# A change to a kernel

A Trainium2 kernel in Tile. Each change is traced through the code before it is run; then its result is given, and at the end why.

## The inputs

From the reference program:

~~~python
D_MODEL = 1024
BATCH = 1
SEQ = 1024
DEPTH = 1
DEC_BATCH = 8
DEC_SEQ = 4
PAST_LEN = 512
PAGE_SIZE = 128
MIX_WIDTH = D_MODEL
ATTN_WIDTH = MIX_WIDTH // 2
SSM_WIDTH = MIX_WIDTH - ATTN_WIDTH
HEAD_DIM = 64
N_HEADS = ATTN_WIDTH // HEAD_DIM
SSM_GROUP = 16
N_GROUPS = SSM_WIDTH // SSM_GROUP
STATE_DIM = 64
D_FF = 4 * D_MODEL
PLE_DIM = 256
Q_BLOCK = 128
IN_WIDTH = 3 * ATTN_WIDTH + N_HEADS + SSM_WIDTH
ALPHA = (2.0 * DEPTH) ** 0.25
BETA = (8.0 * DEPTH) ** -0.25
LN_EPS = 1e-5
FGATE_BIAS = 3.0
DT_MIN = 1e-3
DT_MAX = 1e-1
NEG_INF = -1e30
kernel_name = "fox_s5_parallel_heads_deepnorm_step"
~~~

The reference program's inputs, by name, type and shape:

~~~text
x_prompt: float32 [1, 1024, 1024]
x_sample: float32 [8, 4, 1024]
cache_k: float32 [1, 40, 128, 8, 64]
cache_v: float32 [1, 40, 128, 8, 64]
cache_logf: float32 [1, 40, 128, 8]
state_re: float32 [1, 8, 32, 64]
state_im: float32 [1, 8, 32, 64]
page_table: int32 [8, 4]
p_prompt: float32 [1, 1, 1024, 256]
p_sample: float32 [1, 8, 4, 256]
ln_in_g: float32 [1024]
ln_in_b: float32 [1024]
w_in: float32 [1, 1024, 2056]
b_f: float32 [1, 8]
lam_re: float32 [1, 32, 64]
lam_im: float32 [1, 32, 64]
log_dt: float32 [1, 32]
b_re: float32 [1, 32, 64, 16]
b_im: float32 [1, 32, 64, 16]
c_re: float32 [1, 32, 16, 64]
c_im: float32 [1, 32, 16, 64]
d_skip: float32 [1, 32, 16]
w_glu: float32 [1, 512, 512]
b_glu: float32 [1, 512]
w_out: float32 [1, 1024, 1024]
ln1_g: float32 [1, 1024]
ln1_b: float32 [1, 1024]
w_up: float32 [1, 1024, 4096]
w_down: float32 [1, 4096, 1024]
w_pe: float32 [1, 256, 1024]
w_pg: float32 [1, 1024, 1024]
b_pg: float32 [1, 1024]
ln2_g: float32 [1, 1024]
ln2_b: float32 [1, 1024]
~~~

## The kernel

This version passes the check below. Parts that the changes do not touch are left out, as marked.

~~~python
from contextlib import ExitStack
import numpy as np
import concourse.bass as bass
import concourse.tile as tile
from concourse import mybir
F32 = mybir.dt.float32
F32R = mybir.dt.float32r
I32 = mybir.dt.int32
U32 = mybir.dt.uint32
AF = mybir.ActivationFunctionType
ALU = mybir.AluOpType
AX = mybir.AxisListType
PSUM = bass.MemoryType.PSUM
DRAM = bass.MemoryType.DRAM
D = 1024
T = 1024
NS = 32
NT = T + NS
KD = D // 128
CH = NT // 3
HN = NT // 2
PC = NT // 4
H = 8
HD = 64
AW = 512
L = 8
NC = T // L
CB = NC + 8
NG = 32
GH = 16
FF = 4096
ALPHA = float(2.0 ** 0.25)
EPS = 1e-5
NEG = -1e30
TWO_PI = 6.283185307179586
MAGIC = 12582912.0
# ... lines 37 to 60 left out
def fox_s5_step(tc, a, o):
    nc = tc.nc
    V, S, G, PE, SY = nc.vector, nc.scalar, nc.gpsimd, nc.tensor, nc.sync
    ctx = ExitStack()
    def pool(name, bufs=1, stack=ctx, side="left", space=None):
        if space is DRAM:
            return stack.enter_context(tc.tile_pool(name=name, bufs=bufs, space=space))
        kw = {} if space is None else {"space": space}
        return stack.enter_context(tc.tile_pool(name=name, bufs=bufs, side=side, reuse_waits="tile", **kw))
    def tt(e, out, x, y, op):
        e.tensor_tensor(out, x, y, op=op)
    def ts(e, out, x, s1, op0, s2=None, op1=None):
        if op1 is None:
            e.tensor_scalar(out, x, s1, None, op0=op0)
        else:
            e.tensor_scalar(out, x, s1, s2, op0=op0, op1=op1)
    def stt(out, x, s, y, op0, op1):
        V.scalar_tensor_tensor(out=out, in0=x, scalar=s, in1=y, op0=op0, op1=op1)
    def f(x):
        return x.bitcast(F32)
    MUL, ADD, SUB, MAX, MIN = ALU.mult, ALU.add, ALU.subtract, ALU.max, ALU.min
# ... lines 82 to 85 left out
    def psum(name, **bufs):
        if cur:
            cur["ctx"].close()
        cur["ctx"] = ExitStack()
        cur["pool"] = pool(name, stack=cur["ctx"], space=PSUM)
        cur["bufs"] = bufs
    def bank2(name, tag="w"):
        return cur["pool"].tile([128, 2, 512], F32, tag=tag, name=name, bufs=cur["bufs"][tag])
    def bank(name="x", tag="b"):
        return cur["pool"].tile([128, 512], F32, tag=tag, name=name, bufs=cur["bufs"][tag])
    psum("psA", w=2, b=2, f=2)
    cst = cp.tile([128, OM], F32, name="cst")
    ident = cst[:, IDENT:IDENT + 128]
    hd = dp.tile([NT, D], F32, name="hd")
    qd = dp.tile([2, AW, NT], F32, name="qd")
    kkd = dp.tile([2, AW, NT], F32, name="kkd")
    vd = dp.tile([NT, AW], F32, name="vd")
    mixd = dp.tile([D, NT], F32, name="mixd")
    ud = dp.tile([4, 128, L * CB], F32, name="ud")
    yd = dp.tile([4, 128, L * CB], F32, name="yd")
    kd = dp.tile([NG, GH, 128], F32, name="kd")
    rld = dp.tile([H, T], F32, name="rld")
    mxd = dp.tile([H, 2, 8, 128], F32, name="mxd")
    cad = dp.tile([H, 10, T], F32, name="cad")
    pfd = dp.tile([8, H, 512], F32, name="pfd")
    lfd = dp.tile([8, H, 4], F32, name="lfd")
    w_in = a["w_in"][0]
    tiles = [(i * 128, 128) for i in range(8)] + [(T, NS)]
    mh = cp.tile([128, 1], F32, name="mh")
    V.memset(mh, -0.5)
    def tok_rows(prompt, sample, t0, r):
        return prompt[t0:t0 + r] if t0 < T else sample
    x_p, x_s = a["x_prompt"][0], a["x_sample"].rearrange("b t d -> (b t) d")
    def col128(vec, n, name, p=cp):
        t = p.tile([128, n], F32, name=name)
        SY.dma_start(out=t, in_=vec.rearrange("(k p) -> p k", p=128))
        return t
    def bcast(vec, name, p):
        t = p.tile([128, D], F32, name=name)
        SY.dma_start(out=t, in_=vec.rearrange("(o d) -> o d", o=1).broadcast_to([128, D]))
        return t
    def load_w(ap, nk=8, hi_eng=None):
        raw = wp.tile([128, nk, 128], F32, tag="raw", name="raw", bufs=2)
        SY.dma_start(out=raw, in_=ap.rearrange("(k p) c -> p k c", p=128))
        hi = wp.tile([128, nk, 128], F32R, tag="whi", name="whi", bufs=2)
        lo = wp.tile([128, nk, 128], F32R, tag="wlo", name="wlo", bufs=2)
        S.copy(hi, raw)
        tt(V, lo, raw, f(hi), SUB)
        return hi, lo
    def mm3(outs, w, x, nk):
        whi, wlo = w
        xhi, xlo = x
        for out, c0, n in outs:
            for k in range(nk):
                for i, (wt, xt) in enumerate(((whi, xhi), (whi, xlo), (wlo, xhi))):
                    PE.matmul(out, lhsT=wt[:, k], rhs=xt[:, k, c0:c0 + n],
                              start=(k == 0 and i == 0), stop=(k == nk - 1 and i == 2))
    def dense(w, x, nk, n=CH, last=CH):
        p2, p1 = bank2("mm2"), bank("mm1")
        mm3([(p2[:, 0, :n], 0, n), (p2[:, 1, :n], n, n), (p1[:, :last], 2 * n, last)], w, x, nk)
        return p2[:, :, :n], p1[:, :last]
    def ln_norm(p, halves, r):
        st = p.tile([128, 2, 6], F32, tag="lnst", name="st", bufs=3)
        for j, x in enumerate(halves):
            V.bn_stats(out=st[:r, j, :], in_=x)
        mv = p.tile([128, 2], F32, tag="lnmv", name="mv", bufs=3)
        V.bn_aggr(out=mv[:r], in_=st[:r])
        rs = p.tile([128, 1], F32, tag="lnrs", name="rs", bufs=3)
        ts(V, rs[:r], mv[:r, 1:2], EPS, ADD)
        tt(G, rs[:r], rs[:r], mh[:r], ALU.pow)
        nb = p.tile([128, 1], F32, tag="lnnb", name="nb", bufs=3)
        stt(nb[:r], mv[:r, 0:1], -1.0, rs[:r], MUL, MUL)
        return nb, rs
    hctx = ExitStack()
    hp = pool("hT", stack=hctx)
    hhi = hp.tile([128, KD, NT], F32R, name="hhi")
    hlo = hp.tile([128, KD, NT], F32R, name="hlo")
    with ExitStack() as st0:
        lp = pool("ln0", stack=st0, side="right")
        def load_x(i):
            t0, r = tiles[i]
            xt = lp.tile([128, D], F32, tag="x", name="xt", bufs=3)
            SY.dma_start(out=xt[:r], in_=tok_rows(x_p, x_s, t0, r))
            return xt
        xts = [load_x(0)]
        SY.dma_start(out=ident, in_=a["consts"][:, IDENT:IDENT + 128])
        g_b = bcast(a["ln_in_g"], "lng", lp)
        b_b = bcast(a["ln_in_b"], "lnb", lp)
        wvh = lp.tile([128, KD, AW], F32R, name="wvh")
        wvl = lp.tile([128, KD, AW], F32R, name="wvl")
        for k in range(0, KD, 2):
            raw = wp.tile([128, 2, AW], F32, tag="raw", name="rawv", bufs=2)
# ... lines 178 to 182 left out
        for i, (t0, r) in enumerate(tiles):
            xt = xts[i] if i < 3 else load_x(i)
            nb, rs = ln_norm(lp, [xt[:r, :512], xt[:r, 512:]], r)
            ht = lp.tile([128, D], F32, tag="h", name="ht", bufs=2)
# ... lines 187 to 200 left out
            vs = lp.tile([128, AW], F32, tag="v", name="vs", bufs=2)
# ... lines 202 to 204 left out
    SY.dma_start(out=cst[:, TRI:OM], in_=a["consts"][:, TRI:OM])
# ... lines 206 to 213 left out
    with ExitStack() as st1:
        sc = pool("ssmc", stack=st1)
        sp = pool("ssm", 1, stack=st1, side="right")
        NP2 = 2 * HD
        def bc(x, shape, *axes):
            for ax in axes:
                x = x.unsqueeze(ax)
            return x.broadcast_to(shape)
        def small(name):
            return sc.tile([128, NG], F32, name=name)
        def flip(name="xps"):
            return bank(name, "f")
        lamt = sc.tile([64, 2, 64], F32, name="lamt")
# ... lines 227 to 231 left out
        lam = sc.tile([128, 2, NG], F32, name="lam")
# ... lines 233 to 235 left out
        SY.dma_start(out=ldt, in_=a["log_dt"].broadcast_to([128, NG]))
        def exp_acc(x, name):
            n, r, q = small(name + "n"), small(name + "r"), small(name + "q")
            ni = sc.tile([128, NG], I32, name=name + "i")
# ... lines 240 to 258 left out
        def wrap(x, name):
            n, r = small(name + "n"), small(name + "r")
            ts(V, n, x, 1.0 / TWO_PI, MUL, MAGIC, ADD)
            ts(V, n, n, MAGIC, SUB)
            stt(r, n, -C1, x, MUL, ADD)
            stt(r, n, -C2, r, MUL, ADD)
            stt(r, n, -C3, r, MUL, ADD)
            ts(V, r, r, 3.1415925, MIN, -3.1415925, MAX)
            return r
        hpi = sc.tile([128, 1], F32, name="hpi")
        V.memset(hpi, float(np.pi / 2))
        dt = exp_acc(ldt, "dt")
        th, mg = small("th"), small("mg")
# ... lines 272 to 276 left out
        S.activation(out=sn, in_=thr, func=AF.Sin)
        S.activation(out=cs, in_=thr, func=AF.Abs)
        S.activation(out=cs, in_=cs, func=AF.Sin, scale=-1.0, bias=hpi)
        pr = sc.tile([128, 9, NG], F32, name="pr")
        pi = sc.tile([128, 9, NG], F32, name="pi")
# ... lines 282 to 285 left out
        ta = sc.tile([128, 4, NG], F32, name="ta")
# ... lines 287 to 296 left out
        den, nr, cr_, ci_, tb = small("den"), small("nr"), small("cfr"), small("cfi"), small("tb")
# ... lines 298 to 311 left out
        bbr, bbi = (sc.tile(sh, F32, name=n) for n in ("bbr", "bbi"))
        bri = ep.tile([128, 2, NG, GH], F32, tag="e", name="bri")
        bre, bim = bri[:, 0], bri[:, 1]
        tc1 = ep.tile(sh, F32, tag="kt", name="tc1", bufs=1)
# ... lines 316 to 324 left out
        p1, p2 = (sc.tile([128, 9, NG], F32, name=n) for n in ("p1", "p2"))
        q1, q2 = (sc.tile([128, L, NG], F32, name=n) for n in ("q1", "q2"))
# ... lines 327 to 336 left out
        crr, cii = (sc.tile([128, NG, GH], F32, name=n) for n in ("crr", "cii"))
        for dst, nm in ((crr, "c_re"), (cii, "c_im")):
            ct = ep.tile([128, 4, 2, HD], F32, tag="e", name="ct")
# ... lines 340 to 345 left out
        h0 = sc.tile([128, 8, NG], F32, name="h0")
        h0w = sc.tile([128, 8, NG], F32, name="h0w")
        for dst, order in ((h0, ("state_re", "state_im")), (h0w, ("state_im", "state_re"))):
            t = ep.tile([128, 2, 2, HD], F32, tag="e", name="h0t")
# ... lines 350 to 355 left out
        fs = sc.tile([128, 8, NG], F32, name="fs")
        a4 = sc.tile([128, 2, NG], F32, name="a4")
# ... lines 358 to 364 left out
        hlast = sc.tile([128, NG], F32, name="hlast")
# ... lines 366 to 372 left out
        fr, fh, fl_ = (sc.tile([128, 16], F32, name=n) for n in ("fr", "fh_", "fl_"))
        fhr = sc.tile([128, 16], F32R, name="fhr")
        m8p = sc.tile([128, 16], F32, name="m8p")
# ... lines 376 to 384 left out
        def tables(m):
            tcos = sp.tile(sh, F32, tag="tcos", name="tcos")
            tsin = sp.tile(sh, F32, tag="tsin", name="tsin")
            q = slice(4 * m, 4 * m + 4)
            t1, t2 = (sp.tile(sh, F32, tag=n, name=n) for n in ("ra", "rb"))
            tt(V, t1, bc(fh[:, q], sh, 2), bc(iota, sh, 1), MUL)
            tt(V, t2, bc(fl_[:, q], sh, 2), bc(iota, sh, 1), MUL)
            n = sp.tile(sh, F32, tag="rc", name="rn")
# ... lines 393 to 402 left out
        dsk = sc.tile([128, 8], F32, name="dsk")
# ... lines 404 to 407 left out
        def operators(m):
            gs = slice(8 * m, 8 * m + 8)
            def outer(x, y, n):
                xb = x[:, gs].unsqueeze(2).broadcast_to([128, 8, n, GH])
                yb = y[:, :, gs].rearrange("p j g -> p g j").unsqueeze(3).broadcast_to([128, 8, n, GH])
                return xb, yb
            pt_ = sp.tile([128, 8, 9, GH], F32, tag="pts", name="pts", bufs=2)
            tmp = sp.tile([128, 8, 9, GH], F32, tag="cat", name="cat", bufs=1)
# ... lines 416 to 419 left out
            ab = sp.tile([128, 8, L, GH], F32, tag="ab", name="ab", bufs=1)
            abt = sp.tile([128, 8, L, GH], F32, tag="cat", name="abt", bufs=1)
# ... lines 422 to 424 left out
            q_ = sp.tile([128, 8, 128], F32, tag="qt", name="qt", bufs=2)
# ... lines 426 to 431 left out
            bs = sp.tile([128, 8, 32], F32, tag="bs", name="bs")
# ... lines 433 to 442 left out
            ks = sp.tile([128, 2, 128], F32, tag="ks", name="ks", bufs=1)
# ... lines 444 to 449 left out
            tp = sp.tile([128, 8, 128], F32, tag="toep", name="toep", bufs=2)
# ... lines 451 to 455 left out
        def chunks(w):
            for c in range(3):
                ps = bank("mmc", ptag[0])[:, :CH]
                mm3([(ps, c * CH, CH)], w, (hhi, hlo), KD)
                yield c, ps
        u_t = {}
        def project_u(m):
            w = load_w(w_in[:, 3 * AW + H + 128 * m:3 * AW + H + 128 * (m + 1)])
            us = sp.tile([128, L, CB], F32, tag="us", name="us", bufs=1)
# ... lines 465 to 473 left out
            ut = sp.tile([128, 8, CB], F32, tag="ut", name="ut", bufs=2)
# ... lines 475 to 478 left out
        def mixer(m):
            ut, q_, pt_, tp = u_t.pop(m), qt.pop(m), pts.pop(m), toep.pop(m)
            q4 = slice(4 * m, 4 * m + 4)
            xs = sp.tile([128, 4, 2, CB], F32, tag="xs", name="xs")
# ... lines 483 to 494 left out
            xa, xb, ra, rb = (sp.tile(sh, F32, tag=n, name=n) for n in ("xa", "xb", "ra", "rb"))
# ... lines 496 to 501 left out
            rm = sp.tile(sh, F32, tag="rc", name="rm")
# ... lines 503 to 509 left out
            hs = sp.tile([128, 4, 2, NC + 1], F32, tag="hs", name="hs")
            G.memset(hs[:, :, :, 0:1], 0.0)
            ha, hb = (sp.tile(sh, F32, tag=n, name=n) for n in ("ra", "rb"))
            ra, rb = (sp.tile(sh, F32, tag=n, name=n) for n in ("rc", "rd"))
# ... lines 514 to 525 left out
            yg = sp.tile([128, 8, CB], F32, tag="us", name="yg")
# ... lines 527 to 546 left out
        if True:
            rawf = sp.tile([128, KD, H], F32, tag="ra", name="rawf")
            SY.dma_start(out=rawf, in_=w_in[:, 3 * AW:3 * AW + H].rearrange("(k p) c -> p k c", p=128))
            wf = sp.tile([128, KD, 40], F32R, tag="xs", name="wf")
# ... lines 551 to 553 left out
            bf = sc.tile([8, 1], F32, name="bf")
            SY.dma_start(out=bf, in_=a["b_f"].rearrange("o h -> h o"))
            fx = ep.tile([8, 3, CH], F32, tag="e", name="fx")
# ... lines 557 to 568 left out
            A, B, C, Dd = (sp.tile([128, 72], F32, tag=t, name=n) for n, t in
# ... lines 570 to 585 left out
            lf = ep.tile([8, NT], F32, tag="e", name="lf")
# ... lines 587 to 597 left out
            one = sp.tile([8, T], F32, tag="qt", name="one", bufs=2)
            G.memset(one, 1.0)
            c_ = ep.tile([8, T], F32, tag="e", name="csum")
            V.tensor_tensor_scan(out=c_, data0=one, data1=lf[:, 0:T], initial=0.0, op0=MUL, op1=ADD)
            cx = ep.tile([128, T], F32R, tag="e", name="cx")
# ... lines 603 to 609 left out
        ks_t = cp.tile([128, 4, NS], F32, name="kst")
        qs_t = cp.tile([128, 4, NS], F32, name="qst")
        def project_k(m):
            w = load_w(w_in[:, AW + 128 * m:AW + 128 * (m + 1)])
            ke = ep.tile([128, NT], F32, tag="e", name="ke")
            for c, ps in chunks(w):
                cs_ = slice(c * CH, (c + 1) * CH)
                kh = ep.tile([128, CH], F32R, tag="eh", name="kh")
                kl = ep.tile([128, CH], F32R, tag="el", name="kl")
# ... lines 619 to 625 left out
            for u in range(3):
                kt = ep.tile([128, 4, 128], F32, tag="kt", name="kt", bufs=1)
# ... lines 628 to 638 left out
        def project_q(m):
            w = load_w(w_in[:, 128 * m:128 * (m + 1)])
            for c, ps in chunks(w):
                cs_ = slice(c * CH, (c + 1) * CH)
                qh = ep.tile([128, CH], F32R, tag="eh", name="qh")
                ql = ep.tile([128, CH], F32R, tag="el", name="ql")
                S.mul(qh, ps, -0.125)
                stt(ql, ps, -0.125, f(qh), MUL, SUB)
                SY.dma_start(out=qd[0, 128 * m:128 * m + 128, cs_], in_=f(qh))
                SY.dma_start(out=qd[1, 128 * m:128 * m + 128, cs_], in_=f(ql))
            tt(G, qs_t[:, m], f(qh[:, CH - NS:CH]), f(ql[:, CH - NS:CH]), ADD)
# ... lines 650 to 660 left out
        so = sc.tile([128, 3, 128], F32, name="so")
# ... lines 662 to 676 left out
    msk = ap_.tile([128, 512], F32, name="msk", bufs=1)
    G.memset(msk[:, 0:384], 0.0)
    G.tensor_copy(msk[:, 384:512], cst[:, TRI:TRI + 128])
    lsum = ap_.tile([128, H, 12], F32, name="lsum", bufs=1)
    def maxima(h):
        hs_ = slice(h * 64, h * 64 + 64)
        qa = aq_.tile([128, T], F32R, tag="qa", name="qa", bufs=3)
        qb = aq_.tile([128, T], F32R, tag="qb", name="qb", bufs=3)
        ka = aq_.tile([128, T], F32R, tag="ka", name="ka", bufs=3)
        kb = aq_.tile([128, T], F32R, tag="kb", name="kb", bufs=3)
# ... lines 687 to 689 left out
        SY.dma_start(out=f(qb[0:64]), in_=qd[1, hs_, 0:T])
        SY.dma_start(out=f(kb[0:64]), in_=kkd[0, hs_, 0:T])
        SY.dma_start(out=f(qb[64:68]), in_=cad[h, 0:4])
        SY.dma_start(out=f(kb[64:70]), in_=cad[h, 4:10])
        at[h] = (qa, qb, ka, kb)
        nm = ap_.tile([128, 8], F32, tag="nm", name="nm")
        for i in range(8):
            W = 128 * (i + 1)
# ... lines 698 to 700 left out
            if nb == 2:
                nm1 = ap_.tile([128, 1], F32, tag="nm1", name="nm1")
# ... lines 703 to 719 left out
        mx = ap_.tile([8, 2, 128], F32R, tag="mx", name="mx")
        S.mul(mx[:, 0], t, -1.0)
        stt(mx[:, 1], t, -1.0, f(mx[:, 0]), MUL, SUB)
        SY.dma_start(out=mxd[h].rearrange("a i c -> i a c"), in_=f(mx))
        SY.dma_start(out=f(qb[68:70]), in_=mxd[h].rearrange("a i c -> a (i c)"))
        yield
    def values(h):
        hs_ = slice(h * 64, h * 64 + 64)
        qa, qb, ka, kb = at.pop(h)
        vr = aq_.tile([128, 8, HD], F32, tag="vr", name="vr")
        SY.dma_start(out=vr, in_=vd[0:T].rearrange("(i p) c -> p i c", p=128)[:, :, hs_])
        vv = aq_.tile([128, 8, 2, HD], F32R, tag="vv", name="vv")
# ... lines 732 to 734 left out
        for j in range(8):
            q0 = 128 * j
            ps_ = {}
            for u, (lo, hi) in enumerate(((q0, 512), (max(q0, 512), T))):
# ... lines 739 to 746 left out
                pe = ap_.tile([128, 512], F32, tag="pe", name="pe", bufs=4)[:, 0:n]
                S.activation(out=pe, in_=ps, func=AF.Exp, scale=-1.0)
                ph = ap_.tile([128, 512], F32R, tag="ph", name="ph", bufs=4)[:, 0:n]
                V.tensor_copy(ph, pe)
                pl = ap_.tile([128, 512], F32R, tag="pl", name="pl", bufs=4)[:, 0:n]
                tt(G, pl, pe, f(ph), SUB)
                ps_[u] = (ph, pl)
            for u, (lo, hi) in enumerate(((q0, 512), (max(q0, 512), T))):
# ... lines 755 to 761 left out
                if j == last:
                    ol = ap_.tile([64, 512], F32, tag="ol", name="ol", bufs=1)
                    S.copy(ol, po[u][64:128])
                    oh = ap_.tile([64, 512], F32, tag="oh", name="oh")
# ... lines 766 to 768 left out
    at = {}
    ahead = (x for h in range(H) for x in maxima(h))
    def steps(n):
        for _ in range(n):
            next(ahead, None)
# ... lines 774 to 780 left out
    rl = ap_.tile([128, H, 8], F32, name="rl", bufs=1)
# ... lines 782 to 785 left out
    rlt = ap_.tile([64, 128], F32, name="rlt", bufs=1)
    S.copy(rlt, t)
    SY.dma_start(out=rld.rearrange("h (i c) -> (h i) c", c=128), in_=rlt)
    hctx.close()
    with ExitStack() as st1:
        bp = pool("smp", 2, stack=st1)
        om_c = bp.tile([128, 512], F32, name="om_c", bufs=1)
        SY.dma_start(out=om_c, in_=a["consts"][:, OM:END])
        pt32 = a["page_table"].rearrange("b p -> (b p)").bitcast(I32).rearrange("(n w) -> n w", w=2)[:, 0:1]
        idx = bp.tile([32, 1], I32, name="idx", bufs=1)
        SY.dma_start(out=idx, in_=pt32)
        idr = bp.tile([1, 32], I32, name="idr", bufs=1)
        SY.dma_start(out=idr, in_=pt32.rearrange("n w -> w n"))
        pf = bp.tile([32, 128, H], F32, name="pf", bufs=1)
        G.indirect_dma_start(out=pf.rearrange("n t h -> n (t h)"), out_offset=None,
                             in_=a["cache_logf"][0].rearrange("n t h -> n (t h)"),
                             in_offset=bass.IndirectOffsetOnAxis(ap=idx.bitcast(U32), axis=0))
        pfh = bp.tile([32, H, 128], F32, name="pfh", bufs=1)
# ... lines 804 to 806 left out
        c_ = bp.tile([64, 516], F32, name="c_", bufs=1)
        SY.dma_start(out=c_[:, 0:512], in_=pfd.rearrange("b h t -> (b h) t"))
        SY.dma_start(out=c_[:, 512:516], in_=lfd.rearrange("b h t -> (b h) t"))
        on = bp.tile([64, 516], F32, name="on", bufs=1)
        G.memset(on, 1.0)
        cc = bp.tile([64, 516], F32, name="cc", bufs=1)
        V.tensor_tensor_scan(out=cc, data0=on, data1=c_, initial=0.0, op0=MUL, op1=ADD)
        nc_ = bp.tile([64, 516], F32, name="nc_", bufs=1)
        ts(V, nc_, cc, -1.0, MUL)
        qbd = bp.tile([128, 8, 4, 32], F32, name="qbd", bufs=1)
# ... lines 817 to 820 left out
        vsm = bp.tile([NS, AW], F32, name="vsm", bufs=1)
        SY.dma_start(out=vsm, in_=vd[T:NT])
        oT = bp.tile([128, 4, NS], F32, name="oT", bufs=1)
        for half in range(2):
            sel = cst[0:64, SEL + half * 128:SEL + half * 128 + 128]
            kTs = []
            for b4 in range(4):
                b = half * 4 + b4
                kT = bp.tile([128, 4, 4, 128], F32, tag="kT", name="kT", bufs=4)
                for g in range(4):
                    kp = bp.tile([128, AW], F32, tag="kp", name="kp", bufs=3)
# ... lines 832 to 859 left out
            cq = bp.tile([128, 4], F32, tag="cq", name="cq")
            tt(V, cq, pn[:, 4:8], cst[:, QM:QM + 4], MUL)
            cq1 = bp.tile([128, 1], F32, tag="cq1", name="cq1")
            V.tensor_reduce(out=cq1, in_=cq, axis=AX.X, op=ADD)
            p = bp.tile([128, 516], F32, tag="p", name="p")
            ts(V, p[:, 0:512], ps, cq1, ADD)
            stt(p[:, 512:516], pn[:, 0:4], cq1, cst[:, NM:NM + 4], ADD, ADD)
            nm = bp.tile([128, 1], F32, tag="nm", name="nm")
            V.tensor_reduce(out=nm, in_=p, axis=AX.X, op=MAX, negate=True)
            ll = bp.tile([128, 1], F32, tag="ll", name="ll")
# ... lines 870 to 872 left out
            pT = bp.tile([128, 4, 128], F32, tag="pT", name="pT", bufs=1)
# ... lines 874 to 877 left out
            pe = bp.tile([128, 8, 4], F32, tag="pe", name="pe")
# ... lines 879 to 882 left out
            pnT = bp.tile([32, 128], F32, tag="pnT", name="pnT")
            S.copy(pnT, t[0:32, 0:128])
            po = bank("po", "f")
            for g in range(5):
                for b4 in range(4):
# ... lines 888 to 892 left out
                    vp = bp.tile([128, AW], F32, tag="vp", name="vp", bufs=4)
# ... lines 894 to 899 left out
            om = bp.tile([128, AW], F32, tag="om", name="om", bufs=1)
# ... lines 901 to 906 left out
        SY.dma_start(out=mixd[0:AW, T:NT].rearrange("(k p) c -> p k c", p=128), in_=oT)
    with ExitStack() as st1:
        gp = pool("glu", stack=st1)
        NB = L * CB
        yh = gp.tile([128, 4, NB], F32R, name="yh")
        yl = gp.tile([128, 4, NB], F32R, name="yl")
        for m in range(4):
            yf = gp.tile([128, NB], F32, tag="yf", name="yf", bufs=2)
# ... lines 915 to 917 left out
        for m in range(4):
            w = load_w(a["w_glu"][0][:, 128 * m:128 * m + 128], nk=4)
            sg = gp.tile([128, NB], F32, tag="sg", name="sg", bufs=2)
# ... lines 921 to 925 left out
            yf = gp.tile([128, NB], F32, tag="yf", name="yf2", bufs=2)
            SY.dma_start(out=yf, in_=yd[m])
            mo = gp.tile([128, NT], F32, tag="mo", name="mo")
# ... lines 929 to 934 left out
    ed = dp.tile([D, NT], F32, name="ed")
    with ExitStack() as st2:
        pp = pool("ple", stack=st2, side="right")
        peh = pp.tile([128, 2, NT], F32R, name="peh")
        pel = pp.tile([128, 2, NT], F32R, name="pel")
        for i, (t0, r) in enumerate(tiles):
            pt_ = pp.tile([128, 256], F32, tag="p", name="pt", bufs=3)
# ... lines 942 to 948 left out
        for m in range(8):
            w = load_w(a["w_pe"][0][:, 128 * m:128 * m + 128], nk=2)
            em = pp.tile([128, NT], F32, tag="em", name="em", bufs=2)
# ... lines 952 to 959 left out
    h1ctx = ExitStack()
    h1p = pool("h1", stack=h1ctx, side="right")
    h1bctx = ExitStack()
    h1b = pool("h1b", stack=h1bctx, side="right")
    ub = {}
    for kh, th in ((0, 0), (1, 0), (1, 1), (0, 1)):
        p = h1b if (kh, th) == (0, 1) else h1p
        ub[kh, th] = [p.tile([128, 4, HN], F32R, name=f"u{n}{kh}{th}") for n in "hl"]
    with ExitStack() as st1:
        wop = pool("wo", stack=st1, side="right")
        op = pool("out", 2, stack=st1)
        woh = wop.tile([128, KD, D], F32R, name="woh")
        wol = wop.tile([128, KD, D], F32R, name="wol")
        for k in range(KD):
            raw = op.tile([128, D], F32, tag="rawo", name="rawo")
# ... lines 975 to 978 left out
        def finish():
            z, t0, r = pend.pop(0)
            u_ = op.tile([128, KD, 128], F32, tag="u", name="u", bufs=1)
# ... lines 982 to 996 left out
        for i, (t0, r) in enumerate(tiles):
            ht = op.tile([128, D], F32, tag="ht", name="ht")
            SY.dma_start(out=ht[:r], in_=hd[t0:t0 + r])
            pss = [bank("pso") for c in range(2)]
            for k0 in (0, 4):
                mx = op.tile([128, 4, 128], F32, tag="mx", name="mx")
                SY.dma_start(out=mx[:, :, :r], in_=mixv[:, k0:k0 + 4, t0:t0 + r])
                if k0 == 0 and t0 < T:
                    rb = op.tile([128, 4, 128], F32, tag="rb", name="rb")
# ... lines 1006 to 1009 left out
                mh_ = op.tile([128, 4, 128], F32R, tag="mxh", name="mxh")
                ml_ = op.tile([128, 4, 128], F32R, tag="mxl", name="mxl")
# ... lines 1012 to 1019 left out
            z = op.tile([128, D], F32, tag="z", name="z", bufs=3)
# ... lines 1021 to 1030 left out
    accd = [dp.tile([128, NT], F32, name=f"accd{i}") for i in range(KD)]
    gd = [dp.tile([256, NT], F32, name=f"gd{i}") for i in range(FF // 256)]
    psum("psG", w=4)
    tctx = ExitStack()
    tp_ = pool("comb", stack=tctx)
    tb = [[tp_.tile([128, 4, HN], F32R, name=f"t{n}{j}") for n in "hl"] for j in range(4)]
    def split(x, hi, lo, e=V):
        S.copy(hi, x)
        tt(e, lo, x, f(hi), SUB)
    with ExitStack() as st1:
        pp = pool("gate", stack=st1, side="right")
        for k in range(4):
            x, y = [pp.tile([128, 2, HN], F32, tag=f"x{j}", name="x", bufs=2) for j in range(2)]
            for th in range(2):
                for kh, z in enumerate((x, y)):
                    uh, ul = ub[kh, th]
                    tt(G, z[:, th], f(uh[:, k]), f(ul[:, k]), ADD)
            x11, x12, x21, x22 = x[:, 0], x[:, 1], y[:, 0], y[:, 1]
            tt(G, x11, x12, x11, SUB)
            tt(G, x12, x22, x12, SUB)
            tt(G, x22, x22, x11, SUB)
            tt(G, x21, x21, x22, SUB)
            for t, (hi, lo) in zip((x11, x22, x12, x21), tb):
                split(t, hi[:, k], lo[:, k])
        for m in range(8):
            w = load_w(a["w_pg"][0][:, 128 * m:128 * m + 128])
            sg = pp.tile([128, NT], F32, tag="sg", name="sgp", bufs=2)
# ... lines 1058 to 1067 left out
            em = pp.tile([128, NT], F32, tag="em", name="emr", bufs=2)
            SY.dma_start(out=em, in_=ed[128 * m:128 * m + 128])
            tt(V, em, em, sg, MUL)
            h1 = pp.tile([128, 2, HN], F32, tag="h1", name="h1t", bufs=2)
# ... lines 1072 to 1074 left out
            stt(em, h1.rearrange("p a n -> p (a n)"), ALPHA, em, MUL, ADD)
            SY.dma_start(out=accd[m], in_=em)
    h1bctx.close()
    def sums(p, x11, x12, x21, x22, n):
        s1, s2, s3, s4 = (p.tile([128, n, 128], F32, tag=f"s{j}", name="s") for j in range(4))
        tt(G, s1, x21, x22, ADD)
        tt(G, s2, s1, x11, SUB)
        tt(G, s3, x11, x21, SUB)
        tt(G, s4, x12, s2, SUB)
        return s1, s2, s3, s4
    def ring(p, x, n, bufs, e=V):
        hi = p.tile([128, n, 128], F32R, tag="ah", name="ah", bufs=bufs)
        lo = p.tile([128, n, 128], F32R, tag="al", name="al", bufs=bufs)
        split(x, hi, lo, e)
        return hi, lo
    def wraw():
        return (wp.tile([128, 8, 128], d, tag=t, name=t, bufs=2)
                for t, d in (("raw", F32), ("whi", F32R), ("wlo", F32R)))
    def product(ps, w, x, n, start):
        for k in range(n):
            for j, (wt, xt) in enumerate(((w[0], x[0]), (w[0], x[1]), (w[1], x[0]))):
                for p in range(2):
                    PE.matmul(ps[p][:, :PC], lhsT=wt[:, k], rhs=xt[:, k, p * PC:(p + 1) * PC],
                              start=(start and k == 0 and j == 0), stop=(k == n - 1 and j == 2), skip_group_check=True)
    psum("psU", a=2, b=4, c=2)
    xs_ = (ub[0, 0], tb[1], ub[1, 0], tb[0], tb[2], ub[1, 1], tb[3])
    NP_ = FF // 256
    with ExitStack() as st1:
        up_ = pool("up", stack=st1, side="right")
        for i in range(NP_):
            r0, hi, lo = wraw()
            r1 = up_.tile([128, KD, 128], F32, tag="raw", name="raw1", bufs=2)
# ... lines 1107 to 1113 left out
            ca, cb = (up_.tile([128, NT], F32, tag=n, name=n) for n in ("ca", "cb"))
            tl = lambda n: [up_.tile([128, PC], F32, tag=f"{n}{p}", name=n) for p in range(2)]
            p1, p5, u2, v = (tl(n) for n in ("p1", "p5", "u2", "v"))
            at = lambda x, h, p: x[:, h * HN + p * PC:h * HN + (p + 1) * PC]
            product(pa, ws[0], xs_[0], 4, True)
            for p in range(2):
                S.copy(p1[p], pa[p][:, :PC])
            product(pb, ws[1], xs_[1], 4, True)
            for p in range(2):
                tt(V, u2[p], pb[p][:, :PC], p1[p], ADD)
            product(pa, ws[2], xs_[2], 4, False)
            for p in range(2):
                S.copy(at(ca, 0, p), pa[p][:, :PC])
            product(pc, ws[3], xs_[3], 4, True)
            for p in range(2):
                S.copy(p5[p], pc[p][:, :PC])
            product(pb, ws[4], xs_[4], 4, False)
            for p in range(2):
                tt(V, v[p], pb[p][:, :PC], p1[p], ADD)
                tt(G, at(cb, 1, p), v[p], p5[p], ADD)
            product(pc, ws[5], xs_[5], 4, False)
            for p in range(2):
                tt(V, at(ca, 1, p), pc[p][:, :PC], u2[p], ADD)
            product(pb, ws[6], xs_[6], 4, False)
            for p in range(2):
                tt(V, at(cb, 0, p), pb[p][:, :PC], p1[p], ADD)
            for z, c in ((i, ca), (i + NP_, cb)):
                stt(c, c, 0.0, c, MAX, MUL)
                SY.dma_start(out=gd[z // 2][z % 2 * 128:z % 2 * 128 + 128], in_=c)
    h1ctx.close()
    tctx.close()
    psum("psD", b=8)
    NG_ = NP_ // 2
    pctx = ExitStack()
    pap = pool("pacc", stack=pctx)
    P1, P6, P7, P5, P2, P3, P4, P8 = range(8)
    pacc = [pap.tile([128, 8, HN], F32, name=f"pacc{m}") for m in range(4)]
    for m in range(4):
        for u in range(2):
            SY.dma_start(out=pacc[m][:, P2 + 2 * u:P4 + 2 * u], in_=accd[m + 4 * u].rearrange("p (a n) -> p a n", a=2))
    acc = [pacc[m % 4][:, P2 + m // 4 * 2:P4 + m // 4 * 2].rearrange("p a n -> p (a n)") for m in range(KD)]
    dctx = ExitStack()
    dn = pool("down", stack=dctx, side="right")
    gctx = ExitStack()
    dg = pool("downg", stack=gctx, side="right")
    def put(x, e=V):
        hi = dn.tile([128, 2, HN], F32R, tag="xh", name="xh", bufs=8)
        lo = dn.tile([128, 2, HN], F32R, tag="xl", name="xl", bufs=8)
        split(x, hi, lo, e)
        return hi, lo
    def gload(gr):
        res = []
        for z in (gr, gr + NG_):
            g = dg.tile([128, 2, NT], F32, tag="g", name="g", bufs=3)
            SY.dma_start(out=g, in_=gd[z].rearrange("(k p) t -> p k t", p=128))
            res += [g[:, :, 0:HN], g[:, :, HN:NT]]
        return res
    def q(x, fh, dh):
        return x.rearrange("p (f k h) c -> p f k h c", f=2, k=2)[:, fh, :, dh]
    def dload(gr, m):
        raw, hi, lo = wraw()
        for j, z in enumerate((2 * gr, 2 * gr + NP_)):
            for dh in range(2):
                d0 = (4 * dh + m) * 128
                SY.dma_start(out=q(raw, j, dh),
                             in_=a["w_down"][0][z * 128:z * 128 + 256, d0:d0 + 128].rearrange("(k p) c -> p k c", p=128))
        return raw, hi, lo
    for gr in range(NG_ - 1):
        x11, x12, x21, x22 = gload(gr)
        xs_ = {P1: put(x11), P2: put(x21), P3: put(x22)}
        tt(G, x11, x12, x11, SUB)
        xs_[P5] = put(x11)
        tt(G, x12, x22, x12, SUB)
        xs_[P7] = put(x12, V)
        tt(G, x22, x22, x11, SUB)
        xs_[P6] = put(x22)
        tt(G, x21, x21, x22, SUB)
        xs_[P4] = put(x21, V)
        for m in range(4):
            raw, hi, lo = dload(gr, m)
            split(raw, hi, lo)
            ss = sums(dg, q(raw, 0, 0), q(raw, 1, 0), q(raw, 0, 1), q(raw, 1, 1), 2)
            s1, s2, s3, s4 = (ring(dn, x, 2, 8, V) for x in ss)
            x11, x12, x22 = ((q(hi, fh, dh), q(lo, fh, dh)) for fh, dh in ((0, 0), (1, 0), (1, 1)))
            for j, w in ((P1, x11), (P2, x12), (P3, s4), (P5, s1), (P7, s3), (P6, s2), (P4, x22)):
                ps = [bank("pd") for p in range(2)]
                product(ps, w, xs_[j], 2, True)
# ... lines 1201 to 1206 left out
            if gr == NG_ - 2:
                x = pacc[m]
                for n, (o, z) in enumerate(((P6, P1), (P2, P1), (P3, P5), (P7, P6), (P3, P6), (P4, P7), (P8, P5), (P8, P7))):
                    tt((V, G, G, V, V, V, G, G)[n], x[:, o], x[:, o], x[:, z], ADD)
    x11, x12, x21, x22 = gload(NG_ - 1)
    xs_ = [(put(x11), put(x21)), (put(x12), put(x22))]
    gctx.close()
    ws = []
    for m in range(4):
        raw, hi, lo = dload(NG_ - 1, m)
        if m < 2:
            split(raw, hi, lo)
            ws.append([[(q(hi, fh, dh), q(lo, fh, dh)) for fh in range(2)] for dh in range(2)])
        else:
            ws.append([[ring(dn, q(raw, fh, dh), 2, 8) for fh in range(2)] for dh in range(2)])
    psum("psL", w=2, b=4)
    with ExitStack() as st1:
        lp = pool("ln2", 2, stack=st1, side="right")
        g_b = bcast(a["ln2_g"][0], "l2g", lp)
        b_b = bcast(a["ln2_b"][0], "l2b", lp)
        done = 0
        for c0 in range(0, NT, PC):
# ... lines 1229 to 1239 left out
            for t0, r in tiles[done:]:
# ... lines 1241 to 1244 left out
                for k in range(KD):
                    PE.transpose(ps[:r, k // 4, (k % 4) * 128:(k % 4) * 128 + 128], acc[k][:, t0:t0 + r], ident)
                nb, rs = ln_norm(lp, [ps[:r, 0], ps[:r, 1]], r)
                z = lp.tile([128, D], F32, tag="z", name="z")
                S.activation(out=z[:r].rearrange(dv, c=2), in_=ps[:r], func=AF.Identity, scale=rs[:r], bias=nb[:r])
                tt(V, z[:r], z[:r], g_b[:r], MUL)
                tt(G, z[:r], z[:r], b_b[:r], ADD)
                SY.dma_start(out=tok_rows(a["o_yp"], a["o_ys"], t0, r), in_=z[:r])
    dctx.close()
    pctx.close()
    cur["ctx"].close()
    ctx.close()
_INS = ["x_prompt", "x_sample", "cache_k", "cache_v", "cache_logf", "state_re", "state_im", "page_table",
# ... lines 1258 to 1260 left out
_OUTS = [("o_yp", (T, D), (1, T, D)), ("o_ys", (NS, D), (8, 4, D)),
# ... lines 1262 to 1265 left out
def kernel(**inputs):
# ... lines 1267 to 1270 left out
    for name in _INS + ["consts"]:
# ... lines 1272 to 1275 left out
        a[name] = nc.dram_tensor(f"in_{name}_dram", x.shape, mybir.dt.from_np(x.dtype), kind="ExternalInput").ap()
    for name, shape, _ in _OUTS:
        a[name] = nc.dram_tensor(f"out_{name}_dram", shape, F32, kind="ExternalOutput").ap()
# ... lines 1279 to 1283 left out
~~~

## The check

Each version is built for the chip and then run in the instruction-level simulator with its race detector on. The run must end, and the outputs must be finite and agree with the reference within bounds. A version can fail by a data race, a semaphore race, a deadlock, NaN or inf, wrong values, a read of memory that it has not written, or a refusal by the build. The simulator fills memory that was never written with NaN and refuses most reads of bytes that still belong to an earlier tile. Tile gives a tile its slot at its first write; tiles of one tag take their slots in the order in which the code first writes them, while other ready work may be reordered; a deadlock over slots is found when the kernel is built.

## Change 1, to the kernel above

~~~diff
--- before.py
+++ after.py
@@ -960,9 +960,9 @@
     h1ctx = ExitStack()
     h1p = pool("h1", stack=h1ctx, side="right")
     h1bctx = ExitStack()
-    h1b = pool("h1b", stack=h1bctx, side="right")
+    h1b = pool("h1b", stack=h1bctx)
     ub = {}
-    for kh, th in ((0, 0), (1, 0), (1, 1), (0, 1)):
+    for kh, th in ((1, 1), (0, 0), (1, 0), (0, 1)):
         p = h1b if (kh, th) == (0, 1) else h1p
         ub[kh, th] = [p.tile([128, 4, HN], F32R, name=f"u{n}{kh}{th}") for n in "hl"]
     with ExitStack() as st1:
@@ -1032,26 +1032,13 @@
     gd = [dp.tile([256, NT], F32, name=f"gd{i}") for i in range(FF // 256)]
     psum("psG", w=4)
     tctx = ExitStack()
-    tp_ = pool("comb", stack=tctx)
+    tp_ = pool("comb", stack=tctx, side="right")
     tb = [[tp_.tile([128, 4, HN], F32R, name=f"t{n}{j}") for n in "hl"] for j in range(4)]
     def split(x, hi, lo, e=V):
         S.copy(hi, x)
         tt(e, lo, x, f(hi), SUB)
     with ExitStack() as st1:
-        pp = pool("gate", stack=st1, side="right")
-        for k in range(4):
-            x, y = [pp.tile([128, 2, HN], F32, tag=f"x{j}", name="x", bufs=2) for j in range(2)]
-            for th in range(2):
-                for kh, z in enumerate((x, y)):
-                    uh, ul = ub[kh, th]
-                    tt(G, z[:, th], f(uh[:, k]), f(ul[:, k]), ADD)
-            x11, x12, x21, x22 = x[:, 0], x[:, 1], y[:, 0], y[:, 1]
-            tt(G, x11, x12, x11, SUB)
-            tt(G, x12, x22, x12, SUB)
-            tt(G, x22, x22, x11, SUB)
-            tt(G, x21, x21, x22, SUB)
-            for t, (hi, lo) in zip((x11, x22, x12, x21), tb):
-                split(t, hi[:, k], lo[:, k])
+        pp = pool("gate", stack=st1)
         for m in range(8):
             w = load_w(a["w_pg"][0][:, 128 * m:128 * m + 128])
             sg = pp.tile([128, NT], F32, tag="sg", name="sgp", bufs=2)
@@ -1074,6 +1061,20 @@
                 tt(G, h1[:, th], f(uh[:, m % 4]), f(ul[:, m % 4]), ADD)
             stt(em, h1.rearrange("p a n -> p (a n)"), ALPHA, em, MUL, ADD)
             SY.dma_start(out=accd[m], in_=em)
+            if m < 4:
+                k = m
+                x, y = [pp.tile([128, 2, HN], F32, tag=f"x{j}", name="x") for j in range(2)]
+                for th in range(2):
+                    for kh, z in enumerate((x, y)):
+                        uh, ul = ub[kh, th]
+                        tt(G, z[:, th], f(uh[:, k]), f(ul[:, k]), ADD)
+                x11, x12, x21, x22 = x[:, 0], x[:, 1], y[:, 0], y[:, 1]
+                tt(G, x11, x12, x11, SUB)
+                tt(G, x12, x22, x12, SUB)
+                tt(G, x22, x22, x11, SUB)
+                tt(G, x21, x21, x22, SUB)
+                for t, (hi, lo) in zip((x11, x22, x12, x21), tb):
+                    split(t, hi[:, k], lo[:, k])
     h1bctx.close()
     def sums(p, x11, x12, x21, x22, n):
         s1, s2, s3, s4 = (p.tile([128, n, 128], F32, tag=f"s{j}", name="s") for j in range(4))
@@ -1083,10 +1084,9 @@
         tt(G, s4, x12, s2, SUB)
         return s1, s2, s3, s4
     def ring(p, x, n, bufs, e=V):
-        hi = p.tile([128, n, 128], F32R, tag="ah", name="ah", bufs=bufs)
-        lo = p.tile([128, n, 128], F32R, tag="al", name="al", bufs=bufs)
-        split(x, hi, lo, e)
-        return hi, lo
+        x_ = p.tile([128, 2, n, 128], F32R, tag="a", name="a", bufs=bufs)
+        split(x, x_[:, 0], x_[:, 1], e)
+        return x_[:, 0], x_[:, 1]
     def wraw():
         return (wp.tile([128, 8, 128], d, tag=t, name=t, bufs=2)
                 for t, d in (("raw", F32), ("whi", F32R), ("wlo", F32R)))
@@ -1100,7 +1100,7 @@
     xs_ = (ub[0, 0], tb[1], ub[1, 0], tb[0], tb[2], ub[1, 1], tb[3])
     NP_ = FF // 256
     with ExitStack() as st1:
-        up_ = pool("up", stack=st1, side="right")
+        up_ = pool("up", stack=st1)
         for i in range(NP_):
             r0, hi, lo = wraw()
             r1 = up_.tile([128, KD, 128], F32, tag="raw", name="raw1", bufs=2)
@@ -1115,56 +1115,53 @@
             tl = lambda n: [up_.tile([128, PC], F32, tag=f"{n}{p}", name=n) for p in range(2)]
             p1, p5, u2, v = (tl(n) for n in ("p1", "p5", "u2", "v"))
             at = lambda x, h, p: x[:, h * HN + p * PC:h * HN + (p + 1) * PC]
-            product(pa, ws[0], xs_[0], 4, True)
-            for p in range(2):
-                S.copy(p1[p], pa[p][:, :PC])
-            product(pb, ws[1], xs_[1], 4, True)
-            for p in range(2):
-                tt(V, u2[p], pb[p][:, :PC], p1[p], ADD)
-            product(pa, ws[2], xs_[2], 4, False)
-            for p in range(2):
-                S.copy(at(ca, 0, p), pa[p][:, :PC])
-            product(pc, ws[3], xs_[3], 4, True)
-            for p in range(2):
-                S.copy(p5[p], pc[p][:, :PC])
-            product(pb, ws[4], xs_[4], 4, False)
-            for p in range(2):
-                tt(V, v[p], pb[p][:, :PC], p1[p], ADD)
-                tt(G, at(cb, 1, p), v[p], p5[p], ADD)
-            product(pc, ws[5], xs_[5], 4, False)
-            for p in range(2):
-                tt(V, at(ca, 1, p), pc[p][:, :PC], u2[p], ADD)
-            product(pb, ws[6], xs_[6], 4, False)
-            for p in range(2):
-                tt(V, at(cb, 0, p), pb[p][:, :PC], p1[p], ADD)
+            def evac(n):
+                for p in range(2):
+                    if n == 0:
+                        S.copy(p1[p], pa[p][:, :PC])
+                    elif n == 1:
+                        tt(V, u2[p], pb[p][:, :PC], p1[p], ADD)
+                    elif n == 2:
+                        S.copy(at(ca, 0, p), pa[p][:, :PC])
+                    elif n == 3:
+                        S.copy(p5[p], pc[p][:, :PC])
+                    elif n == 4:
+                        tt(V, v[p], pb[p][:, :PC], p1[p], ADD)
+                        tt(G, at(cb, 1, p), v[p], p5[p], ADD)
+                    elif n == 5:
+                        tt(V, at(ca, 1, p), pc[p][:, :PC], u2[p], ADD)
+                    else:
+                        tt(V, at(cb, 0, p), pb[p][:, :PC], p1[p], ADD)
+            for n in ((0, 2, 1, 3, 4, 5, 6) if i == 0 else (0, 1, 2, 3, 4, 5, 6)):
+                product((pa, pb, pa, pc, pb, pc, pb)[n], ws[n], xs_[n], 4, n in (0, 1, 3))
+                evac(n)
             for z, c in ((i, ca), (i + NP_, cb)):
                 stt(c, c, 0.0, c, MAX, MUL)
                 SY.dma_start(out=gd[z // 2][z % 2 * 128:z % 2 * 128 + 128], in_=c)
+    tctx.close()
     h1ctx.close()
-    tctx.close()
     psum("psD", b=8)
     NG_ = NP_ // 2
-    pctx = ExitStack()
-    pap = pool("pacc", stack=pctx)
+    dctx = ExitStack()
+    dw = pool("downw", stack=dctx)
+    pap = pool("pacc", stack=dctx)
+    dn = pool("down", stack=dctx, side="right")
     P1, P6, P7, P5, P2, P3, P4, P8 = range(8)
-    pacc = [pap.tile([128, 8, HN], F32, name=f"pacc{m}") for m in range(4)]
-    for m in range(4):
-        for u in range(2):
-            SY.dma_start(out=pacc[m][:, P2 + 2 * u:P4 + 2 * u], in_=accd[m + 4 * u].rearrange("p (a n) -> p a n", a=2))
+    pacc = {m: (dn if m == 3 else pap).tile([128, 8, HN], F32, name=f"pacc{m}") for m in (3, 0, 1, 2)}
     acc = [pacc[m % 4][:, P2 + m // 4 * 2:P4 + m // 4 * 2].rearrange("p a n -> p (a n)") for m in range(KD)]
-    dctx = ExitStack()
-    dn = pool("down", stack=dctx, side="right")
-    gctx = ExitStack()
-    dg = pool("downg", stack=gctx, side="right")
+    gn = [0]
+    def gslot(shape):
+        n = gn[0] % 3
+        gn[0] += 1
+        return dn.tile(shape, F32, tag=f"g{n}", name="g")
     def put(x, e=V):
-        hi = dn.tile([128, 2, HN], F32R, tag="xh", name="xh", bufs=8)
-        lo = dn.tile([128, 2, HN], F32R, tag="xl", name="xl", bufs=8)
-        split(x, hi, lo, e)
-        return hi, lo
+        xx = dn.tile([128, 2, 2, HN], F32R, tag="x", name="x", bufs=8)
+        split(x, xx[:, 0], xx[:, 1], e)
+        return xx[:, 0], xx[:, 1]
     def gload(gr):
         res = []
         for z in (gr, gr + NG_):
-            g = dg.tile([128, 2, NT], F32, tag="g", name="g", bufs=3)
+            g = gslot([128, 2, NT])
             SY.dma_start(out=g, in_=gd[z].rearrange("(k p) t -> p k t", p=128))
             res += [g[:, :, 0:HN], g[:, :, HN:NT]]
         return res
@@ -1184,16 +1181,20 @@
         tt(G, x11, x12, x11, SUB)
         xs_[P5] = put(x11)
         tt(G, x12, x22, x12, SUB)
-        xs_[P7] = put(x12, V)
+        xs_[P7] = put(x12, G)
         tt(G, x22, x22, x11, SUB)
         xs_[P6] = put(x22)
         tt(G, x21, x21, x22, SUB)
-        xs_[P4] = put(x21, V)
+        xs_[P4] = put(x21, G)
         for m in range(4):
             raw, hi, lo = dload(gr, m)
+            if gr == 0:
+                for u in range(2):
+                    SY.dma_start(out=pacc[m][:, P2 + 2 * u:P4 + 2 * u],
+                                 in_=accd[m + 4 * u].rearrange("p (a n) -> p a n", a=2))
             split(raw, hi, lo)
-            ss = sums(dg, q(raw, 0, 0), q(raw, 1, 0), q(raw, 0, 1), q(raw, 1, 1), 2)
-            s1, s2, s3, s4 = (ring(dn, x, 2, 8, V) for x in ss)
+            ss = sums(dw, q(raw, 0, 0), q(raw, 1, 0), q(raw, 0, 1), q(raw, 1, 1), 2)
+            s1, s2, s3, s4 = (ring(dw, x, 2, 6, G) for x in ss)
             x11, x12, x22 = ((q(hi, fh, dh), q(lo, fh, dh)) for fh, dh in ((0, 0), (1, 0), (1, 1)))
             for j, w in ((P1, x11), (P2, x12), (P3, s4), (P5, s1), (P7, s3), (P6, s2), (P4, x22)):
                 ps = [bank("pd") for p in range(2)]
@@ -1210,7 +1211,6 @@
                     tt((V, G, G, V, V, V, G, G)[n], x[:, o], x[:, o], x[:, z], ADD)
     x11, x12, x21, x22 = gload(NG_ - 1)
     xs_ = [(put(x11), put(x21)), (put(x12), put(x22))]
-    gctx.close()
     ws = []
     for m in range(4):
         raw, hi, lo = dload(NG_ - 1, m)
@@ -1218,12 +1218,14 @@
             split(raw, hi, lo)
             ws.append([[(q(hi, fh, dh), q(lo, fh, dh)) for fh in range(2)] for dh in range(2)])
         else:
-            ws.append([[ring(dn, q(raw, fh, dh), 2, 8) for fh in range(2)] for dh in range(2)])
+            ws.append([[ring(dw, q(raw, fh, dh), 2, 6) for fh in range(2)] for dh in range(2)])
     psum("psL", w=2, b=4)
     with ExitStack() as st1:
-        lp = pool("ln2", 2, stack=st1, side="right")
-        g_b = bcast(a["ln2_g"][0], "l2g", lp)
-        b_b = bcast(a["ln2_b"][0], "l2b", lp)
+        lp = pool("ln2", 2, stack=st1)
+        gb = gslot([128, 2, NT])
+        for j, x in enumerate((a["ln2_g"][0], a["ln2_b"][0])):
+            SY.dma_start(out=gb[:, j, 0:D], in_=x.rearrange("(o d) -> o d", o=1).broadcast_to([128, D]))
+        g_b, b_b = gb[:, 0, 0:D], gb[:, 1, 0:D]
         done = 0
         for c0 in range(0, NT, PC):
             th = c0 // HN
@@ -1245,13 +1247,13 @@
                 for k in range(KD):
                     PE.transpose(ps[:r, k // 4, (k % 4) * 128:(k % 4) * 128 + 128], acc[k][:, t0:t0 + r], ident)
                 nb, rs = ln_norm(lp, [ps[:r, 0], ps[:r, 1]], r)
-                z = lp.tile([128, D], F32, tag="z", name="z")
+                gn[0] += gn[0] % 3 == 1
+                z = gslot([128, 2, NT])[:, 0, 0:D]
                 S.activation(out=z[:r].rearrange(dv, c=2), in_=ps[:r], func=AF.Identity, scale=rs[:r], bias=nb[:r])
                 tt(V, z[:r], z[:r], g_b[:r], MUL)
                 tt(G, z[:r], z[:r], b_b[:r], ADD)
                 SY.dma_start(out=tok_rows(a["o_yp"], a["o_ys"], t0, r), in_=z[:r])
     dctx.close()
-    pctx.close()
     cur["ctx"].close()
     ctx.close()
 _INS = ["x_prompt", "x_sample", "cache_k", "cache_v", "cache_logf", "state_re", "state_im", "page_table",
~~~

### Trace

1. Hunks in order.
- a. `h1b` loses `side="right"` (left); `ub` creation order changes.
- b. `comb` goes right, `gate` left; the `tb` sum loop is removed from the front.
- c. That loop reappears inside the `m` loop for `m < 4`; tags `x0`, `x1` lose `bufs=2`.
- d. `ring` makes one tile, tag `a`, holding hi and lo.
- e. `up` goes left.
- f. Evacuations move into `evac(n)`; trip `i == 0` runs 0,2,1,3,4,5,6; `tctx` closes before `h1ctx`.
- g. New pool `downw` (left) on `dctx`, where `pacc` (left) and `down` (right) now stand too; `pacc3` lives in `dn`; `gslot` rotates tags `g0..g2`; `put` makes one tile, tag `x`, 8 slots.
- h. Two `put` subtractions move to G; `pacc` loads move into `gr == 0`; `sums` and `ring` use `dw`, ring with 6 slots, on G.
- i. `gctx.close()` goes; the last-group rings use `dw` with 6 slots; `ln2` goes left; gains and `z` come from `gslot`; `pctx.close()` goes.

2. Hunks a, b, e, f: do the pools close in stack order per side? Right: `h1`, then `wo` (closed with its block), then `comb`; `tctx.close()` precedes `h1ctx.close()`. Left: `h1b`, then `out` (closed), `gate` (closed), `h1bctx.close()`, then `up`. Each side pops last-opened first. `ub` is a dict read by key, so its creation order alters no read.

3. Hunk c: are `x`, `y` sound with one slot each? Trip m=0 writes `x[:, th]`, `y[:, th]` from `ub[kh, th][:, 0]`, does four subtractions in place and splits into `tb[*][:, 0]`. Trip m=1 writes new `x0`, `x1` tiles after the splits of m=0, all traced earlier, so there is no cycle. m=0..3 covers k=0..3 of `tb`. `ub[0, 1]` is read here before `h1bctx.close()`. The G neighbours are `tt(G, h1[:, th], ...)` on another tile; every operand is SBUF. This matters, since the Trainium skill, "GPSIMD Engine Reference", says that engine cannot reach PSUM.

4. Hunk f: does the order 0,2,1 change values? n=0 starts `pa` and copies to `p1`. n=2 accumulates on `pa` with start false, after the copy, by the write-after-read dependency on `pa`. n=1 starts `pb` and reads `p1`, written in evac(0). `pb` is started at n=1 before n=4 and 6; `pc` at n=3 before n=5. `n in (0, 1, 3)` matches the old flags. The tuple `(pa, pb, pa, pc, pb, pc, pb)` matches the old sequence, and each `evac` branch matches its old line. The creation of `pa`, `pb`, `pc`, `ws` (lines 1107 to 1113) is left out.

5. Hunks d, g: shapes. `x_[:, 0]` is `[128, n, 128]`, as `hi` was. `xx[:, 0]` is `[128, 2, HN]`, as before. Per `gr`, `put` makes seven tiles against 8 slots. Trip gr+1 takes the eighth slot, and its second `put` waits for `xs_[P1]` of gr, last read at m=3, traced earlier. The final four `put`s wait the same way.

6. Hunk h, main loop: ring makes `s1..s4` per m against 6 slots. m=0 takes 4; m=1 takes 2 free slots and then waits for two of m=0's four tiles to be freed, read by the P3, P5, P7 and P6 products of m=0, which need nothing from m=1. No cycle. The `pacc[m]` loads at gr=0 write columns P2..P3 (u=0) and P4..P8 (u=1) before the evacuations of that m, which lie in lines 1201 to 1206, left out. G's subtraction reads `raw` sums and `f(hi)`, both SBUF.

7. `gslot` count. `NG_` = 8, `gload` runs for gr=0..6 and once for 7: 16 calls, indices 0..15. For gr, the two tiles take different tags, each waiting on a tile of an earlier gr whose `put`s were traced before. Index 14 is `g2`, 15 is `g0`. `gb` is index 16, tag `g1`; `gn` becomes 17. First `z`: 17%3=2, tag `g2`, gn=18. Second: `g0`, gn=19. Third: 19%3==1 bumps to 20, tag `g2`. So `z` never waits on `gb`. Only columns `0:D` of `gb` and of `z` are written and read. This hunk holds.

8. Hunk i, last group: how many ring tiles are live? For m=2 and m=3, `[[ring(dw, q(raw, fh, dh), 2, 6) for fh in range(2)] for dh in range(2)]` makes 2×2 = 4 tiles each: 8 tiles of tag `a`. Before the change there were 8 slots per tag for 8 tiles, an exact fit. Now there are 6. First writes come in code order: m=2 (dh0 fh0, dh0 fh1, dh1 fh0, dh1 fh1), m=3 (dh0 fh0, dh0 fh1) fill six slots. Tile 7, `ws[3][1][0]`, needs a slot, and so does tile 8.

9. When is a slot released? A tile is released after all its readers. `ws` is read only after `psum("psL", ...)`, inside `for c0 in range(0, NT, PC)`, with c0 = 0, 264, 528, 792 and `th = c0 // HN` = 0, 0, 1, 1. The body (lines 1229 to 1239) is left out. The printed lines show that the weights are loaded once and the loop steps over token chunks, and `acc[k]` for all eight k needs the last group on every token. So `ws[2]` is read on each trip, the last at c0=792, while `ws[3][1]` is needed on trip c0=0 or, at the latest, by the first transposes `acc[k][:, t0:t0 + r]` with k=7.

10. Does that close into a cycle, given that ready work may be reordered? Freeing one of the six tiles needs its c0=792 product. The scheduler could run it early only if its PSUM tile can be had. Pool `psL` has `w=2, b=4`, and tiles of a tag are first written in code order. The product tile for `ws[3][1]` in trip 0 must get its slot before the product tiles of trips 1 to 3, and its first write is a matmul reading tile 7. The chain: tile 7 waits for a slot, the slot waits for a trip-3 product of `ws[2]`, that product's PSUM tile waits behind trip 0's tile for m=3, dh=1, and that tile waits for tile 7. No schedule breaks this chain. The `raw` tag adds nothing: m=2's `raw` waits for the split of m=0 only.

11. Space in the down phase, bytes per partition. `dn`: `pacc3` 16896, `g0..g2` 3×8448 = 25344, `x` 8×8448 = 67584, total 109824. `pap` 50688. `dw`: sums 4×1024, ring 6×2048, total 16384. Sum 176896. Before: `pacc` 67584, `dn` 67584+16384, `dg` 25344+4096 = 180992. This phase shrinks by 4096. In the `ln2` phase the new version keeps 176896 plus small statistics tiles, below the old peak. In the gate phase `x0`, `x1` drop from two slots to one. No refusal for space follows from the printed lines, though `cp`, `wp`, `ep` totals cannot be formed.

12. Weighing. Pool order, the reordered accumulation, the `gslot` rotation and the engine moves all close. The last-group ring needs 8 live tiles of tag `a` and has 6, with readers spread over all four `c0` trips and PSUM slots granted in code order. This holds on every schedule and would be met when the kernel is built, ahead of any run-time fault. The forecast is a deadlock over slots.

Verdict before the run: it deadlocks (chance of passing: 7 in 100).

### Result

The version deadlocked.

~~~text
DeadlockException: Deadlock detected!
Tile a_16756 (needed by I-16757, InstTensorCopy from kernel.py::1038) is waiting for a slot of tag 'a' (without tag= or offset=, a tile's tag is its name) of pool 'downw' (bufs=6); all of that tag's slots are held by a_16731, a_16734, a_16737, a_16740, a_16750, a_16753.
If the tiles on a line above must be live at the same time, raise bufs= for their tag or give some of them another tag.
  line 1281, in kernel: with tile.TileContext(nc, schedule_with_timeline_sim=True) as tc:
~~~

## Trying a fix

Steps 8 to 10 found it. The six holders `a_16731` to `a_16753` are the four m=2 tiles and the dh=0 pair of m=3; `a_16756` is `ws[3][1][0]`, blocked at the `S.copy` in `split`. Two more homes are needed; tag `x` of `down` has eight slots and only four live last-group `put` tiles.

~~~diff
--- before.py
+++ after.py
@@ -1084,6 +1084,6 @@
         tt(G, s4, x12, s2, SUB)
         return s1, s2, s3, s4
-    def ring(p, x, n, bufs, e=V):
-        x_ = p.tile([128, 2, n, 128], F32R, tag="a", name="a", bufs=bufs)
+    def ring(p, x, n, bufs, e=V, tag="a"):
+        x_ = p.tile([128, 2, n, 128], F32R, tag=tag, name="a", bufs=bufs)
         split(x, x_[:, 0], x_[:, 1], e)
         return x_[:, 0], x_[:, 1]
@@ -1219,5 +1219,6 @@
             ws.append([[(q(hi, fh, dh), q(lo, fh, dh)) for fh in range(2)] for dh in range(2)])
         else:
-            ws.append([[ring(dw, q(raw, fh, dh), 2, 6) for fh in range(2)] for dh in range(2)])
+            rp, rn, rt = (dw, 6, "a") if m == 2 else (dn, 8, "x")
+            ws.append([[ring(rp, q(raw, fh, dh), 2, rn, tag=rt) for fh in range(2)] for dh in range(2)])
     psum("psL", w=2, b=4)
     with ExitStack() as st1:
~~~

Tag `a` now holds four live tiles in six slots, and tag `x` holds four `put` tiles plus the four of m=3, exactly eight. Earlier `x` tiles are freed by products of gr 6, traced before. A 2048-byte tile fits an 8448-byte slot, so step 11's total of 176896 stays. The remaining risk is a second fault, in the left-out body of the last loop, hidden by the deadlock. Chance of passing: 85 in 100.

The patched version passed the check.

The run confirms that eight homes for the last group's ring tiles end the deadlock; the patched version was not run on a chip. The patch cures the fault for the check and keeps the six slots and the merged hi/lo tile. It gives up the spare slots of tag `x`: the `m` = 3 tiles now wait for readers of `put` tiles of `gr` = 6. No hunk was tested alone, so none is proven singly.

## Why change 1 failed

The rule comes from the message: tiles of one tag that must be live together need that many slots. The readers of `ws` stand in the part of the `c0` loop that is not printed, and the message does not name the link that closes the cycle; it is likely the PSUM tiles of `psL`. Before the change, tags `ah` and `al` had eight slots each, an exact fit.

On a chip. The build stops while the instructions are being ordered, so no program exists and nothing reaches a chip.

The trace in hindsight. The forecast was right, and step 8 decided it. Steps 9 and 10 rested on the left-out body of the `c0` loop. The message confirms that no holder is freed, but does not name the PSUM chain of step 10. Steps 4 and 6 also rested on left-out lines. Step 7 says too much in one detail: indices 0, 1 and 2 are the first tiles of their tags, so they wait for no tile of an earlier `gr`. The forecast does not turn on it.

The patched version differs from the failing one only in where the four ring tiles of `m` = 3 live. Its run therefore settles, for the check, pool order, the reordered accumulation, the `gslot` rotation and the main loop with six ring slots. It also settles space, with the total of step 11 unchanged. No second fault showed.

To carry over. When a change lowers `bufs` for a tag, count the tiles at every call that uses the tag. Check first those kept in a list such as `ws` and read only in a later loop, since they may all have to be live at once.
